# A change to a kernel

A Trainium2 kernel in Tile. Each change is traced through the code before it is run; then its result is given, and at the end why.

## The inputs

From the reference program:

~~~python
D_MODEL = 1024
BATCH = 1
SEQ = 128
DEPTH = 1
DEC_BATCH = 1
DEC_SEQ = 512
PAST_LEN = 128
GRID_W = 64
Q_BLOCK = 128
ROPE_BASE = 10000.0
NORM_EPS = 1e-6
MASK_VALUE = -1e30
LOG_FLOOR = 1e-30
N_MOD = 6
N_BRANCH = 4
BRANCH_W = 512
D_FF = 4 * D_MODEL
HGRN_HEADS = 4
HGRN_DK = 128
HGRN_DV = 128
HGRN_CHUNK = 32
SWA_HEADS = 8
SWA_KV_HEADS = 2
SWA_HEAD_DIM = 64
SWA_WINDOW = 128
MLA_HEADS = 8
MLA_Q_RANK = 256
MLA_KV_RANK = 128
MLA_NOPE = 64
MLA_ROPE = 32
MLA_V = 64
GQA_HEADS = 8
GQA_KV_HEADS = 2
GQA_HEAD_DIM = 64
D_IN = sum(w for _, w in IN_SPLITS)
kernel_name = 'hybrid_diffusion_prefix_trunk_step'
~~~

The reference program's inputs, by name, type and shape:

~~~text
x_prompt: float32 [1, 128, 1024]
x_sample: float32 [1, 512, 1024]
state_hgrn: float32 [1, 1, 2, 4, 128, 128]
cache_swa_k: float32 [1, 1, 128, 2, 64]
cache_swa_v: float32 [1, 1, 128, 2, 64]
cache_mla_ckv: float32 [1, 1, 128, 128]
cache_mla_kr: float32 [1, 1, 128, 32]
cache_gqa_k: float32 [1, 1, 128, 2, 64]
cache_gqa_v: float32 [1, 1, 128, 2, 64]
c: float32 [1, 1024]
c_ctx: float32 [1024]
w_ada: float32 [1, 1024, 6144]
b_ada: float32 [1, 6144]
norm_mix_pre: float32 [1, 1024]
norm_mix_post: float32 [1, 1024]
norm_mlp_pre: float32 [1, 1024]
norm_mlp_post: float32 [1, 1024]
w_in: float32 [1, 1024, 8608]
hgrn_lb_fwd: float32 [1, 512]
hgrn_lb_bwd: float32 [1, 512]
hgrn_norm: float32 [1, 512]
swa_sink: float32 [1, 8]
mla_q_norm: float32 [1, 256]
mla_kv_norm: float32 [1, 128]
mla_w_uq: float32 [1, 256, 768]
mla_w_ukv: float32 [1, 128, 1024]
gqa_q_norm: float32 [1, 64]
gqa_k_norm: float32 [1, 64]
w_branch: float32 [1, 4, 512, 1024]
w_out: float32 [1, 1024, 1024]
w_mlp_in: float32 [1, 1024, 4096]
w_mlp_out: float32 [1, 4096, 1024]
~~~

## The kernel

This version passes the check below. Parts that the changes do not touch are left out, as marked.

~~~python
from contextlib import ExitStack
import numpy as np
import concourse.bass as bass
import concourse.tile as tile
from concourse import mybir
from concourse._compat import with_exitstack
from concourse.masks import make_identity
F32 = mybir.dt.float32
F32R = mybir.dt.float32r
U8 = mybir.dt.uint8
AF = mybir.ActivationFunctionType
ALU = mybir.AluOpType
AX = mybir.AxisListType
PSUM = bass.MemoryType.PSUM
D = 1024
TS = 512
TP = 128
T = TS + TP
NT = T // 128
HALF = T // 2
# ... lines 21 to 24 left out
OFF = {}
_o = 0
for _n, _w in (('hq', 512), ('hff', 512), ('hfb', 512), ('hi', 512), ('hg', 512), ('sq', 512), ('sk', 128),
               ('sv', 128), ('mcq', 256), ('mckv', 128), ('mkr', 32), ('gq', 512), ('gk', 128), ('gv', 128),
               ('gates', 4096)):
# ... lines 30 to 35 stand in the diff
        inv = np.float32(10000.0) ** (-np.arange(nf, dtype=np.float32) / np.float32(nf))
        t = np.arange(TS)
        ang = np.stack([(t // 64).astype(np.float32)[:, None] * inv, (t % 64).astype(np.float32)[:, None] * inv], 1)
        cos = np.cos(ang)[:, :, None, :].repeat(2, 2)
        sin = np.sin(ang)
        sin = np.stack([sin, -sin], 2)
        both = np.stack([cos.reshape(TS, d), sin.reshape(TS, d)], 1).astype(np.float32)
        return both.reshape(4, 128, 2, d).transpose(1, 0, 2, 3)
# ... lines 44 to 54 left out
def trunk(ctx, tc, I, O):
    nc = tc.nc
    V, S, G, PE = nc.vector, nc.scalar, nc.gpsimd, nc.tensor
# ... lines 58 to 69 stand in the diff
        return pss.tile([128, 2, 512], F32, tag="sc", name="sc")
# ... lines 71 to 80 stand in the diff
        return t.rearrange(f"p ({' '.join(names)}) -> p {' '.join(names)}", **dict(zip(names, dims)))
    def small(n=512, name="tk"):
        return tk.tile([128, 512], F32, tag="tk", name=name)[:, 0:n]
    def f(ap):
        return ap.bitcast(F32)
# ... lines 86 to 92 left out
    def rest(out, src, hi):
        V.tensor_tensor(out=out, in0=src, in1=f(hi), op=ALU.subtract)
    ident = cp.tile([128, 128], F32, name="ident")
# ... lines 96 to 118 stand in the diff
    V.tensor_tensor(out=lbr, in0=vcol[:, 32:40], in1=vcol[:, 32:40], op=ALU.subtract)
    S.activation(out=lb, in_=lbr, func=AF.Exp)
    V.reciprocal(out=lbr, in_=lb)
    V.tensor_tensor(out=lb, in0=lb, in1=lbr, op=ALU.mult)
    V.tensor_tensor(out=lb, in0=lb, in1=lb, op=ALU.subtract)
    V.tensor_scalar(out=oml, in0=lb, scalar1=-1.0, scalar2=1.0, op0=ALU.mult, op1=ALU.add)
    csig = cp.tile([128, 16], F32, name="csig")
    S.activation(out=csig, in_=vcol[:, 0:16], func=AF.Sigmoid)
    cpad = cp.tile([128, 8, 32], F32, name="cpad")
    V.memset(cpad, 0.0)
    for g in range(2):
        V.tensor_tensor(out=cpad[:, :, g:g + 1], in0=csig[:, g * 8:g * 8 + 8].unsqueeze(2),
                        in1=vcol[:, g * 8:g * 8 + 8].unsqueeze(2), op=ALU.mult)
    ones12 = cp.tile([1, 32], F32, name="ones12")
# ... lines 133 to 135 left out
    V.memset(pow_half, -0.5)
    def rsqrt_mean(ssq, n, w, out):
# ... lines 138 to 182 stand in the diff
                PE.transpose(out=tp[:, k, :], in_=xn[:, 128 * kk:128 * kk + 128], identity=ident)
            tmp = small(name="ht").rearrange("p (k t) -> p k t", k=4)
# ... lines 185 to 191 left out
    def wtile(rows, k0, c0, n, nk):
        raw = wp.tile([128, 1024], F32, tag="wr", name="wr", bufs=3)
        hi = wp.tile([128, 1024], F32R, tag="wh", name="wh")
# ... lines 195 to 201 stand in the diff
        return v(hi), v(lo)
    def plain(w):
        def rows(k0, nk, c0, n):
            yield slice(0, 128), w[k0 * 128:(k0 + nk) * 128, c0:c0 + n].rearrange("(k p) n -> p k n", p=128)
        return rows
    def wgroup(rows, c0, n, k0=0, nk=8):
        per = min(nk, 1024 // (512 if n > 256 else 256))
        out = []
        for k in range(0, nk, per):
            hi, lo = wtile(rows, k0 + k, c0, n, per)
            out += [(hi[:, j], lo[:, j]) for j in range(per)]
        return out
    def t_block(w, m0, X, evac, halves=((0, HALF), (HALF, HALF)), m=128):
        nk = len(w)
        for t0, tn in halves:
            ps = mm_tile()
            for k in range(nk):
                wh, wl = w[k][0][:, m0:m0 + m], w[k][1][:, m0:m0 + m]
                a, b = X[k][0][:, t0:t0 + tn], X[k][1][:, t0:t0 + tn]
                PE.matmul(out=ps[0:m, 0:tn], lhsT=wh, rhs=a, start=(k == 0), stop=False)
# ... lines 222 to 236 stand in the diff
    for tt in range(NT):
        x = big(F32, D, name="x")
        dma(out=x, in_=x_rows(tt))
        xn = xn_all[tt // 2][:, tt % 2]
        ssq = sm.tile([128, 1], F32, tag="ssq", name="ssq")
        S.activation(out=xn, in_=x, func=AF.Square, accum_out=ssq)
# ... lines 243 to 253 stand in the diff
    V.tensor_copy(out=lev_sb, in_=lev_f)
    dma(out=win_sb, in_=I['k_win'])
    sink_b = cp.tile([128, 8], F32, name="sink_b")
    dma(out=sink_b, in_=I['swa_sink'][0].partition_broadcast(128))
    nsink = cp.tile([128, 8], F32, name="nsink")
    V.tensor_scalar(out=nsink, in0=sink_b, scalar1=-1.0, scalar2=None, op0=ALU.mult)
    OT = {}
# ... lines 261 to 270 stand in the diff
        w = wgroup(w_in, OFF['hq'] + 256 * hp, 256)
        for m in range(2):
            def ev(ps, t0, tn, m=m):
                S.activation(out=q[:, m, t0:t0 + tn], in_=ps, func=AF.Sigmoid)
                V.tensor_tensor(out=q[:, m, t0:t0 + tn], in0=q[:, m, t0:t0 + tn], in1=ps, op=ALU.mult)
            t_block(w, 128 * m, hT, ev)
        fg = big(F32, 2, 2, T, name="hf")
        kk = big(F32, 2, 2, T, name="hk")
        for d, nm in enumerate(('hff', 'hfb')):
            w = wgroup(w_in, OFF[nm] + 256 * hp, 256)
            for m in range(2):
                col = 4 * d + 2 * hp + m
                def ev(ps, t0, tn, m=m, d=d):
                    S.activation(out=fg[:, d, m, t0:t0 + tn], in_=ps, func=AF.Sigmoid)
                    S.activation(out=kk[:, d, m, t0:t0 + tn], in_=ps, func=AF.Sigmoid, scale=-1.0)
# ... lines 286 to 288 left out
                G.tensor_scalar(out=kk[:, d, m], in0=kk[:, d, m], scalar1=oml[:, col:col + 1], scalar2=1.0,
                                op0=ALU.mult, op1=ALU.mult)
# ... lines 291 to 349 stand in the diff
                dma(out=st[:, 2 * d + m, 0], in_=I['state_hgrn'][0, 0, d, hd])
        for d in range(2):
            for m in range(2):
# ... lines 353 to 359 left out
                for j, c in enumerate(need[d]):
                    PE.matmul(out=u[:, 128 * j:128 * j + 128], lhsT=kt[:, j], rhs=hV[:, c, 128 * hd:128 * hd + 128],
                              start=True, stop=True)
# ... lines 363 to 369 stand in the diff
                dma(out=O['state'][0, 0, d, hd], in_=fin)
        for c in range(5):
# ... lines 372 to 386 left out
            tp = tp_tile()
            for m in range(2):
                hd = 2 * hp + m
# ... lines 390 to 423 stand in the diff
        t2 = small(n * d, name="rt")
        xv = x.rearrange("p (n d) -> p n d", d=d)
        G.tensor_tensor(out=t2.rearrange("p (n d) -> p n d", d=d), in0=xv, in1=sin, op=ALU.mult)
        V.tensor_tensor(out=out.rearrange("p (n d) -> p n d", d=d), in0=xv, in1=cos, op=ALU.mult)
# ... lines 428 to 432 left out
    def q_evac(src, Q, hs, t0, tn, scale):
        for a in range(2):
            r, o = slice(64 * a, 64 * a + 64), slice(64 - 64 * a, 128 - 64 * a)
            hi, lo = Q[a][r, hs, t0:t0 + tn], Q[a][o, hs, t0:t0 + tn]
            S.activation(out=hi, in_=src[r], func=AF.Copy, scale=scale)
            V.scalar_tensor_tensor(out=lo, in0=src[r], scalar=scale, in1=f(hi), op0=ALU.mult, op1=ALU.subtract)
    def k_evac(src, K, k0, kn):
        for a in range(2):
# ... lines 441 to 444 left out
            rest(K[r, 2, k0:k0 + kn], src[r], hi)
    def unit(n, c, heads, qt, nk, score, pv_mm, sink=False, bands=None):
# ... lines 447 to 453 stand in the diff
            if W > 512:
                sv = sc[:, :, 0:W // 2]
                pv = Pt[:, i, 0:W].rearrange("p (a n) -> p a n", a=2)
# ... lines 457 to 478 left out
        if sink:
# ... lines 480 to 482 left out
            V.tensor_tensor(out=den, in0=den, in1=es, op=ALU.add)
        V.reciprocal(out=rden, in_=den)
# ... lines 485 to 491 stand in the diff
            for kk in range(kn):
                for i in range(2):
# ... lines 494 to 496 left out
            else:
                V.tensor_copy(out=PT[:, kt:kt + kn], in_=tp[:, 0:kn])
        o = pv_tile()
# ... lines 500 to 511 stand in the diff
        def keys_T(src, k0):
            tp = tp_tile()
# ... lines 514 to 517 left out
        for tt in range(NT):
            ps = tok_block(wk, 256, hT, tt)
            key0 = 128 * (tt + 1)
            S.activation(out=Vt[:, tt + 1], in_=ps[:, 128:256], func=AF.Copy)
# ... lines 522 to 538 stand in the diff
        x = small(w, name="tx")
# ... lines 540 to 560 left out
        PE.matmul(out=out, lhsT=Qa, rhs=Ka, start=True, stop=False)
        PE.matmul(out=out, lhsT=Qa[r], rhs=Klo[r], start=False, stop=True)
    yT = [big(F32, 4, T, name="yT") for _ in range(2)]
    def branch_rows(n, paired):
        w = I['w_branch'][0, n]
        def rows(k0, nk, c0, nn):
            if not paired:
                yield slice(0, 128), w[k0 * 128:(k0 + nk) * 128, c0:c0 + nn].rearrange("(k p) n -> p k n", p=128)
            else:
                for kv in range(2):
# ... lines 571 to 598 stand in the diff
                        V.tensor_tensor(out=y[:, t], in0=ps, in1=g[:, t], op=ALU.mult)
                    else:
                        V.tensor_tensor(out=g[:, t], in0=ps, in1=g[:, t], op=ALU.mult)
                        V.tensor_tensor(out=y[:, t], in0=y[:, t], in1=g[:, t], op=ALU.add)
                    if out is not None:
                        hi, lo = out[kk]
# ... lines 605 to 611 stand in the diff
            for j in range(4):
# ... lines 613 to 626 left out
    Q, K, Vt = gqa_like(1, 'sq', 'sk', I['cache_swa_k'][0, 0], I['cache_swa_v'][0, 0], O['swa_k'], O['swa_v'], None)
# ... lines 628 to 634 stand in the diff
    dma(out=kg_b, in_=I['gqa_k_norm'][0].partition_broadcast(128))
    Q, K, Vt = gqa_like(3, 'gq', 'gk', I['cache_gqa_k'][0, 0], I['cache_gqa_v'][0, 0], O['gqa_k'], O['gqa_v'],
# ... lines 637 to 643 stand in the diff
        qg = small(256, name="mqg")
        kg = small(128, name="mkg")
        dma(out=qg, in_=I['mla_q_norm'][0].partition_broadcast(128))
        dma(out=kg, in_=I['mla_kv_norm'][0].partition_broadcast(128))
# ... lines 648 to 666 left out
        dma(out=cc[:, 0:128], in_=I['cache_mla_ckv'][0, 0])
# ... lines 668 to 676 stand in the diff
            S.activation(out=x[:, 256:384], in_=ps[:, 256:384], func=AF.Square, accum_out=ssq[:, 1:2])
# ... lines 678 to 694 left out
            for j in range(2):
                PE.transpose(out=tp[:, j], in_=x[:, 128 * j:128 * j + 128], identity=ident)
# ... lines 697 to 705 stand in the diff
            for k in range(nk):
                raw = wp.tile([128, 1024], F32, tag="wr", name="wr", bufs=3)
                wd = 8 * (a + b)
                dma(out=raw[:, 0:wd], in_=src[k * 128:(k + 1) * 128])
                hi = wp.tile([128, 1024], F32R, tag="wh", name="wh")
# ... lines 711 to 717 left out
                parts[0].append((hi[:, 0:8 * a], lo[:, 0:8 * a]))
# ... lines 719 to 733 stand in the diff
            Qa = [Qv[:, a] for a in range(2)]
            for j in range(2):
                def ev(ps, t0, tn, j=j):
                    q_evac(ps, Qa, j, t0, tn, MS)
                t_block([(x[0], x[1]) for x in wu['uq'][0]], 128 * (2 * h4 + j), cX, ev)
# ... lines 739 to 745 stand in the diff
                    hi, lo, h2 = (QR[32 * r:32 * r + 32, e, t] for r in range(3))
# ... lines 747 to 753 stand in the diff
                S.activation(out=Vt[:, kt], in_=ps[:, 0:256], func=AF.Copy)
            for j in range(2):
                K = big(F32R, 3, T + 128, name="mK")
                def ev(ps, t0, tn):
                    k_evac(ps, K, t0, tn)
                t_block(wu['ukv'][0], 128 * (2 * h4 + j), kX, ev, halves=((0, 384), (384, 384)))
                for qt in range(5):
# ... lines 761 to 768 left out
                    def pv_mm(out, a, kt, PTa, start, stop):
                        h = 2 * j + a
# ... lines 771 to 821 stand in the diff
                r = sm.tile([128, 1], F32, tag="rstd", name="rstd")
# ... lines 823 to 830 stand in the diff
        hhi, hlo, hid = new_T(4, "hid")
# ... lines 832 to 841 stand in the diff
        for j in range(2):
            w = wgroup(w2, 512 * j, 512, k0=4 * qd, nk=4)
            for tt in range(NT):
                ps = tok_block(w, 512, hid, tt)
                ys = y2(tt)[:, 512 * j:512 * j + 512]
                if qd == 0:
# ... lines 848 to 856 stand in the diff
_FULL = {'swa_k': (1, 1, 128, 2, 64), 'swa_v': (1, 1, 128, 2, 64), 'mla_ckv': (1, 1, 128, 128),
# ... lines 858 to 862 left out
    arrays, I = {}, {}
# ... lines 864 to 867 left out
        I[name] = nc.dram_tensor(f"in_{name}", a.shape, mybir.dt.from_np(a.dtype), kind="ExternalInput").ap()
    O = {name: nc.dram_tensor(f"out_{name}", shape, F32, kind="ExternalOutput").ap() for name, shape in _OUTS}
# ... lines 870 to 873 left out
~~~

## The check

Each version is built for the chip and then run in the instruction-level simulator with its race detector on. The run must end, and the outputs must be finite and agree with the reference within bounds. A version can fail by a data race, a semaphore race, a deadlock, NaN or inf, wrong values, a read of memory that it has not written, or a refusal by the build. The simulator fills memory that was never written with NaN and refuses most reads of bytes that still belong to an earlier tile. Tile gives a tile its slot at its first write; tiles of one tag take their slots in the order in which the code first writes them, while other ready work may be reordered; a deadlock over slots is found when the kernel is built.

## Change 1, to the kernel above

~~~diff
--- before.py
+++ after.py
@@ -30,6 +30,8 @@
     OFF[_n] = _o
     _o += _w
 LEVELS = (1, 2, 4, 8, 16, 32, 64)
+SLOTS = 13
+WBUFS = 3
 def shape_constants():
     def rope(d):
         nf = d // 4
@@ -58,12 +60,14 @@
     dma = nc.sync.dma_start
     cp = ctx.enter_context(tc.tile_pool(name="cp", bufs=1))
     sm = ctx.enter_context(tc.tile_pool(name="sm", bufs=6))
-    wp = ctx.enter_context(tc.tile_pool(name="wp", bufs=4))
-    bg = ctx.enter_context(tc.tile_pool(name="bg", bufs=11))
+    wp = ctx.enter_context(tc.tile_pool(name="wp", bufs=WBUFS))
+    bg = ctx.enter_context(tc.tile_pool(name="bg", bufs=SLOTS))
     tk = ctx.enter_context(tc.tile_pool(name="tk", bufs=4))
+    mixers = ExitStack()
+    mc = mixers.enter_context(tc.tile_pool(name="mc", bufs=1))
     psm = ctx.enter_context(tc.tile_pool(name="psm", bufs=2, space=PSUM))
     pss = ctx.enter_context(tc.tile_pool(name="pss", bufs=2, space=PSUM))
-    pst = ctx.enter_context(tc.tile_pool(name="pst", bufs=1, space=PSUM))
+    pst = ctx.enter_context(tc.tile_pool(name="pst", bufs=2, space=PSUM))
     def mm_tile():
         return psm.tile([128, 512], F32, tag="mm", name="mm")
     def sc_tile():
@@ -71,10 +75,10 @@
     def tp_tile():
         return pst.tile([128, 4, 128], F32, tag="tp", name="tp")
     def pv_tile():
-        return pst.tile([128, 512], F32, tag="pv", name="pv")
-    def big(dt, *dims, name="g", pool=None):
+        return pst.tile([128, 512], F32, tag="tp", name="pv")
+    def big(dt, *dims, name="g"):
         n = int(np.prod(dims))
-        t = (pool or bg).tile([128, 2560], dt, tag="g", name=name)[:, 0:n]
+        t = bg.tile([128, 2560], dt, tag="g", name=name)[:, 0:n]
         if len(dims) == 1:
             return t
         names = "abcd"[:len(dims)]
@@ -96,23 +100,24 @@
     make_identity(nc, ident)
     def x_rows(tt):
         return I['x_sample'][0, tt * 128:(tt + 1) * 128, :] if tt < 4 else I['x_prompt'][0]
-    vrows = cp.tile([40, 128], F32, name="vrows")
+    vrows = cp.tile([44, 128], F32, name="vrows")
     for r0, n, ap in ((0, 8, I['c'].rearrange("o (k p) -> (o k) p", p=128)),
                       (8, 8, I['c_ctx'].rearrange("(k p) -> k p", p=128)),
                       (16, 8, I['norm_mix_pre'][0].rearrange("(k p) -> k p", p=128)),
                       (24, 8, I['norm_mlp_pre'][0].rearrange("(k p) -> k p", p=128)),
                       (32, 4, I['hgrn_lb_fwd'][0].rearrange("(k p) -> k p", p=128)),
-                      (36, 4, I['hgrn_lb_bwd'][0].rearrange("(k p) -> k p", p=128))):
+                      (36, 4, I['hgrn_lb_bwd'][0].rearrange("(k p) -> k p", p=128)),
+                      (40, 4, I['hgrn_norm'][0].rearrange("(k p) -> k p", p=128))):
         dma(out=vrows[r0:r0 + n], in_=ap)
-    rope_sb = cp.tile([128, 4 * 2 * 64 + 4 * 2 * 32], F32, name="rope_sb")
-    lev_sb = cp.tile([128, 7, 128], U8, name="lev_sb")
-    win_sb = cp.tile([128, 2, 128], F32, name="win_sb")
+    rope_sb = mc.tile([128, 4 * 2 * 64 + 4 * 2 * 32], F32, name="rope_sb")
+    lev_sb = mc.tile([128, 7, 128], U8, name="lev_sb")
+    win_sb = mc.tile([128, 2, 128], F32, name="win_sb")
     rope64 = rope_sb[:, 0:512].rearrange("p (t c d) -> p t c d", t=4, c=2)
     rope32 = rope_sb[:, 512:768].rearrange("p (t c d) -> p t c d", t=4, c=2)
     vt_ps = tp_tile()
-    PE.transpose(out=vt_ps[:, 0, 0:40], in_=vrows, identity=ident[0:40, 0:40])
-    vcol = cp.tile([128, 40], F32, name="vcol")
-    V.tensor_copy(out=vcol, in_=vt_ps[:, 0, 0:40])
+    PE.transpose(out=vt_ps[:, 0, 0:44], in_=vrows, identity=ident[0:44, 0:44])
+    vcol = cp.tile([128, 44], F32, name="vcol")
+    V.tensor_copy(out=vcol, in_=vt_ps[:, 0, 0:44])
     lb = cp.tile([128, 8], F32, name="lb")
     lbr = cp.tile([128, 8], F32, name="lbr")
     oml = cp.tile([128, 8], F32, name="oml")
@@ -138,45 +143,60 @@
         ms = sm.tile([128, 16], F32, tag="ms", name="ms")
         V.tensor_scalar(out=ms[:, 0:n], in0=ssq, scalar1=1.0 / w, scalar2=EPS, op0=ALU.mult, op1=ALU.add)
         G.tensor_tensor(out=out, in0=ms[:, 0:n], in1=pow_half[:, 0:n], op=ALU.pow)
-    modcol = cp.tile([128, 3, 4, 4, 2], F32, name="modcol")
-    modrow = {}
-    def ada(gr):
-        ps = pv_tile()
-        b = big(F32, 2048, name="bada")
-        dma(out=b[0:1], in_=I['b_ada'][0:1, gr * 2048:(gr + 1) * 2048])
+    modcol = cp.tile([128, 12, 4, 2], F32, name="modcol")
+    def ada_src(k, nk, p, n):
+        return I['w_ada'][0, k * 128:(k + nk) * 128, p * 512:(p + n) * 512].rearrange("(k p) c -> p k c", p=128)
+    def ada_early(pieces):
+        def load(k):
+            if k % 2 == 0:
+                load.w = big(F32, 2, 2, 512, name="wada")
+                for j, p in enumerate(pieces):
+                    dma(out=load.w[:, :, j], in_=ada_src(k, 2, p, 1))
+            return [load.w[:, k % 2, j] for j in range(2)]
+        return ada(pieces, load)
+    def ada_late(p0):
+        def load(k):
+            out = []
+            for j in range(0, 4, 2):
+                w = wp.tile([128, 1024], F32, tag="wr", name="wada2", bufs=3)
+                dma(out=w, in_=ada_src(k, 1, p0 + j, 2)[:, 0])
+                out += [w[:, 0:512], w[:, 512:1024]]
+            return out
+        return ada(range(p0, p0 + 4), load)
+    def ada(pieces, load):
+        n = len(pieces)
+        ps = pst.tile([128, 512], F32, tag="tp", name="adaps")
         for k in range(8):
-            w = big(F32, 2048, name="wada")
-            dma(out=w, in_=I['w_ada'][0, k * 128:(k + 1) * 128, gr * 2048:(gr + 1) * 2048])
-            for j in range(4):
-                PE.matmul(out=ps[32 * j:32 * j + 32, :], lhsT=cpad[:, k, :], rhs=w[:, 512 * j:512 * j + 512],
-                          start=(k == 0), stop=False, tile_position=(0, 32 * j))
-        for j in range(4):
-            PE.matmul(out=ps[32 * j:32 * j + 32, :], lhsT=ones12, rhs=b[0:1, 512 * j:512 * j + 512],
-                      start=False, stop=True, tile_position=(0, 32 * j))
-        row = cp.tile([128, 512], F32, name=f"modrow{gr}", tag="modrow", bufs=2)
-        S.activation(out=row, in_=ps, func=AF.Copy)
-        modrow[gr] = row
+            for j, w in enumerate(load(k)):
+                PE.matmul(out=ps[32 * j:32 * j + 32, :], lhsT=cpad[:, k, :], rhs=w, start=(k == 0), stop=False,
+                          tile_position=(0, 32 * j))
+        for j, p in enumerate(pieces):
+            b = small(name="bada")
+            dma(out=b[0:1], in_=I['b_ada'][0:1, p * 512:(p + 1) * 512])
+            PE.matmul(out=ps[32 * j:32 * j + 32, :], lhsT=ones12, rhs=b[0:1], start=False, stop=True,
+                      tile_position=(0, 32 * j))
+        row = small(name="modrow")
+        S.activation(out=row[0:32 * n], in_=ps[0:32 * n], func=AF.Copy)
         tp = tp_tile()
         for i in range(4):
-            PE.transpose(out=tp[:, i, :], in_=row[:, 128 * i:128 * i + 128], identity=ident)
-        for g in range(2):
-            V.tensor_copy(out=modcol[:, gr, :, :, g].rearrange("p j i -> p i j"),
-                          in_=tp.rearrange("p i (j r) -> p i j r", j=4)[:, :, :, g])
+            PE.transpose(out=tp[:, i, 0:32 * n], in_=row[0:32 * n, 128 * i:128 * i + 128],
+                         identity=ident[0:32 * n, 0:32 * n])
+        for j, p in enumerate(pieces):
+            V.tensor_copy(out=modcol[:, p], in_=tp[:, :, 32 * j:32 * j + 2])
+        return row
     def mcol(which):
-        gr, j = divmod(2 * which, 4)
-        return modcol[:, gr, j:j + 2].rearrange("p j i g -> p (j i) g")
-    def make_scale(which, gain_rows, name):
-        s = cp.tile([128, 8, 2], F32, name=name)
-        gain = vcol[:, gain_rows:gain_rows + 8].unsqueeze(2).to_broadcast([128, 8, 2])
-        V.scalar_tensor_tensor(out=s, in0=mcol(which), scalar=1.0, in1=gain, op0=ALU.add, op1=ALU.mult)
-        return s
+        return modcol[:, 2 * which:2 * which + 2].rearrange("p j i g -> p (j i) g")
+    def make_scale(s, which, gain_rows, half):
+        gain = vcol[:, gain_rows + 4 * half:gain_rows + 4 * half + 4].unsqueeze(2).to_broadcast([128, 4, 2])
+        V.scalar_tensor_tensor(out=s[:, 4 * half:4 * half + 4], in0=mcol(which)[:, 4 * half:4 * half + 4], scalar=1.0,
+                               in1=gain, op0=ALU.add, op1=ALU.mult)
     def new_T(n, name):
         his = [big(F32R, 4, T, name=name + "h") for _ in range(n // 4)]
         los = [big(F32R, 4, T, name=name + "l") for _ in range(n // 4)]
         return his, los, [(his[k // 4][:, k % 4], los[k // 4][:, k % 4]) for k in range(n)]
-    def to_hT(xn, tt, scale, shift, his, los):
+    def to_hT(xn, tt, scale, shift, his, los, k4s=(0, 1)):
         g = 0 if tt < 4 else 1
-        for k4 in range(2):
+        for k4 in k4s:
             tp = tp_tile()
             for k in range(4):
                 kk = 4 * k4 + k
@@ -195,7 +215,10 @@
         lo = wp.tile([128, 1024], F32R, tag="wl", name="wl")
         v = lambda t: t[:, 0:nk * n].rearrange("p (k n) -> p k n", k=nk)
         for part, src in rows(k0, nk, c0, n):
-            dma(out=v(raw)[part], in_=src)
+            dst = v(raw)[part]
+            if len(src.shape) < 3 or len(dst.shape) < 3:
+                dst = dst.rearrange("p (a d) -> p a d", d=src.shape[-1])
+            dma(out=dst, in_=src)
         m = nk * n
         copy_r(G, hi[:, 0:m], raw[:, 0:m])
         rest(lo[:, 0:m], raw[:, 0:m], hi[:, 0:m])
@@ -222,15 +245,24 @@
                 PE.matmul(out=ps[0:m, 0:tn], lhsT=wh, rhs=b, start=False, stop=False)
                 PE.matmul(out=ps[0:m, 0:tn], lhsT=wl, rhs=a, start=False, stop=(k == nk - 1))
             evac(ps[0:m, 0:tn], t0, tn)
-    def tok_block(w, n, X, tt):
+    def tok_block(w, n, X, tt, ps=None, start=True, stop=True):
         nk = len(w)
-        ps = mm_tile()
+        ps = mm_tile() if ps is None else ps
         for k in range(nk):
             a, b = X[k][0][:, 128 * tt:128 * tt + 128], X[k][1][:, 128 * tt:128 * tt + 128]
-            PE.matmul(out=ps[:, 0:n], lhsT=a, rhs=w[k][0], start=(k == 0), stop=False)
+            PE.matmul(out=ps[:, 0:n], lhsT=a, rhs=w[k][0], start=(start and k == 0), stop=False)
             PE.matmul(out=ps[:, 0:n], lhsT=a, rhs=w[k][1], start=False, stop=False)
-            PE.matmul(out=ps[:, 0:n], lhsT=b, rhs=w[k][0], start=False, stop=(k == nk - 1))
+            PE.matmul(out=ps[:, 0:n], lhsT=b, rhs=w[k][0], start=False, stop=(stop and k == nk - 1))
         return ps
+    def tok_group(rows, c0, n, X, halfway=lambda half: None):
+        a, b, c = sc_tile(), sc_tile(), mm_tile()
+        banks = [a[:, 0], a[:, 1], b[:, 0], b[:, 1], c]
+        for half in range(2):
+            halfway(half)
+            w = wgroup(rows, c0, n, k0=4 * half, nk=4)
+            for tt in range(NT):
+                tok_block(w, n, X[4 * half:4 * half + 4], tt, ps=banks[tt], start=(half == 0), stop=(half == 1))
+        return banks
     w_in = plain(I['w_in'][0])
     h_hi, h_lo, hT = new_T(8, "hT")
     xn_all = [big(F32, 2, D, name="xn01"), big(F32, 2, D, name="xn23"), big(F32, 1, D, name="xn4")]
@@ -243,11 +275,17 @@
         r = sm.tile([128, 1], F32, tag="rstd", name="rstd")
         rsqrt_mean(ssq, 1, D, r)
         V.tensor_scalar(out=xn, in0=x, scalar1=r, scalar2=None, op0=ALU.mult)
-    ada(0)
-    s1 = make_scale(1, 16, "s1")
+    s1 = cp.tile([128, 8, 2], F32, name="s1")
     sh1 = mcol(0)
+    hV = big(F32, NT, 512, name="hV")
+    def early(half):
+        ada_early((half, 2 + half))
+        make_scale(s1, 1, 16, half)
+        for tt in range(NT):
+            to_hT(xn_all[tt // 2][:, tt % 2], tt, s1, sh1, h_hi, h_lo, (half,))
+    hv_ps = tok_group(w_in, OFF['hi'], 512, hT, early)
     for tt in range(NT):
-        to_hT(xn_all[tt // 2][:, tt % 2], tt, s1, sh1, h_hi, h_lo)
+        S.activation(out=hV[:, tt], in_=hv_ps[tt], func=AF.Copy)
     dma(out=rope_sb, in_=I['k_rope'])
     lev_f = big(F32, 7, 128, name="lev_f")
     dma(out=lev_f, in_=I['k_lev'])
@@ -261,10 +299,10 @@
     def new_o(n):
         his, los, X = new_T(4, "o")
         OT[n] = (his[0], los[0], X)
-    def o_evac(n, c0, cn, t0, src):
-        hi = OT[n][0][:, c0:c0 + cn, t0:t0 + 128]
+    def o_evac(n, c, t0, src):
+        hi = OT[n][0][:, c, t0:t0 + 128]
         S.activation(out=hi, in_=src, func=AF.Copy)
-        rest(OT[n][1][:, c0:c0 + cn, t0:t0 + 128], src, hi)
+        rest(OT[n][1][:, c, t0:t0 + 128], src, hi)
     def hgrn_project(hp):
         qa = big(F32, 4, T, name="qA")
         q = qa[:, 0:2]
@@ -291,59 +329,49 @@
             V.tensor_scalar(out=fg[:, d], in0=fg[:, d], scalar1=LOG_FLOOR, scalar2=None, op0=ALU.max)
         return qa, fg, kk
     def hgrn_core(hp, qa, fg, kk, hV, hG, hx):
-        N = 2 * T
         fl = lambda t: t.rearrange("p m t -> p (m t)")
         q = qa[:, 0:2]
         A = fl(qa[:, 2:4]).rearrange("p (i t) -> p i t", t=128)
-        QPt = big(F32, 2, 2, T, name="QP", pool=hx)
+        QPt = hx.tile([128, 2, 2, T], F32, tag="QP", name="QP")
         QP = [QPt[:, d] for d in range(2)]
         for d in range(2):
             V.tensor_tensor(out=QP[d], in0=q, in1=fg[:, d], op=ALU.mult)
         KR = [kk[:, d] for d in range(2)]
-        P = [fl(fg[:, d]) for d in range(2)]
-        pt = big(F32, 2, 1280, name="Pt", pool=hx)
-        groups = ((0, 8), (8, 2))
-        for i0, n in groups:
+        P = [[fg[:, d, m] for m in range(2)] for d in range(2)]
+        for m in range(2):
             sc = sc_tile()
             L = sc.rearrange("p a (b t) -> p (a b) t", t=128)
-            for i in range(n):
-                m, c = divmod(i0 + i, 5)
+            for c in range(5):
                 for d in range(2):
-                    PE.matmul(out=L[:, i, :], lhsT=KR[d][:, m, 128 * c:128 * c + 128],
+                    PE.matmul(out=L[:, c, :], lhsT=KR[d][:, m, 128 * c:128 * c + 128],
                               rhs=q[:, m, 128 * c:128 * c + 128], start=(d == 0), stop=(d == 1))
-            V.tensor_tensor(out=A[:, i0:i0 + n], in0=L[:, 0:n], in1=ident.unsqueeze(1).to_broadcast([128, n, 128]),
+            V.tensor_tensor(out=A[:, 5 * m:5 * m + 5], in0=L[:, 0:5], in1=ident.unsqueeze(1).to_broadcast([128, 5, 128]),
                             op=ALU.mult)
-        off = 0
         for li, h in enumerate(LEVELS):
-            for i0, n in groups:
+            nb = 64 // h
+            nn = T // (2 * h)
+            for m in range(2):
                 sc = sc_tile()
                 L = sc.rearrange("p a (b t) -> p (a b) t", t=128)
-                for i in range(n):
-                    m, c = divmod(i0 + i, 5)
-                    for d in range(2):
-                        sel = 1 - d
+                for d in range(2):
+                    sel = 1 - d
+                    for c in range(5):
                         rhs = QP[d][:, m, 128 * c:128 * c + 128].rearrange("p (n a h) -> p n a h", a=2, h=h)[:, :, sel]
-                        out = L[:, i].rearrange("p (n a h) -> p n a h", a=2, h=h)[:, :, sel]
+                        out = L[:, c].rearrange("p (n a h) -> p n a h", a=2, h=h)[:, :, sel]
                         PE.matmul(out=out, lhsT=KR[d][:, m, 128 * c:128 * c + 128], rhs=rhs, start=True, stop=True)
-                V.copy_predicated(out=A[:, i0:i0 + n], mask=lev_sb[:, li:li + 1].to_broadcast([128, n, 128]),
-                                  data=L[:, 0:n])
-            nn = N // (2 * h)
-            newP = []
-            for d in range(2):
-                pv = P[d].rearrange("p (n a) -> p n a", a=2)
-                qv = fl(QP[d]).rearrange("p (n a h) -> p n a h", a=2, h=h)
-                kv = fl(KR[d]).rearrange("p (n a h) -> p n a h", a=2, h=h)
-                s, o = 1 - d, d
-                bc = lambda x: x.unsqueeze(2).to_broadcast([128, nn, h])
-                V.tensor_tensor(out=qv[:, :, s], in0=qv[:, :, s], in1=bc(pv[:, :, o]), op=ALU.mult)
-                G.tensor_tensor(out=kv[:, :, o], in0=kv[:, :, o], in1=bc(pv[:, :, s]), op=ALU.mult)
-                np_ = pt[:, d, off:off + nn]
-                V.tensor_tensor(out=np_, in0=pv[:, :, 0], in1=pv[:, :, 1], op=ALU.mult)
-                newP.append(np_)
-            off += nn
-            P = newP
+                for d in range(2):
+                    pv = P[d][m].rearrange("p (n a h) -> p n a h", a=2, h=h)[:, :, :, (h - 1) * d]
+                    qv = QP[d][:, m].rearrange("p (n a h) -> p n a h", a=2, h=h)
+                    kv = KR[d][:, m].rearrange("p (n a h) -> p n a h", a=2, h=h)
+                    s, o = 1 - d, d
+                    bc = lambda x: x.unsqueeze(2).to_broadcast([128, nn, h])
+                    V.tensor_tensor(out=qv[:, :, s], in0=qv[:, :, s], in1=bc(pv[:, :, o]), op=ALU.mult)
+                    G.tensor_tensor(out=kv[:, :, o], in0=kv[:, :, o], in1=bc(pv[:, :, s]), op=ALU.mult)
+                    V.tensor_tensor(out=pv[:, :, d], in0=pv[:, :, 0], in1=pv[:, :, 1], op=ALU.mult)
+                V.copy_predicated(out=A[:, 5 * m:5 * m + 5], mask=lev_sb[:, li:li + 1].to_broadcast([128, 5, 128]),
+                                  data=L[:, 0:5])
         need = {0: [0, 1, 2, 4], 1: [3, 2, 1, 4]}
-        st = big(F32, 4, 4, 128, name="St", pool=hx)
+        st = hx.tile([128, 4, 4, 128], F32, tag="St", name="St")
         for d in range(2):
             for m in range(2):
                 hd = 2 * hp + m
@@ -363,7 +391,7 @@
                 s0 = st[:, 2 * d + m]
                 for j in range(3):
                     c = need[d][j]
-                    V.scalar_tensor_tensor(out=s0[:, j + 1], in0=s0[:, j], scalar=P[d][:, 5 * m + c:5 * m + c + 1],
+                    V.scalar_tensor_tensor(out=s0[:, j + 1], in0=s0[:, j], scalar=P[d][m][:, 128 * c + 127 * d:128 * c + 127 * d + 1],
                                            in1=u[:, 128 * j:128 * j + 128], op0=ALU.mult, op1=ALU.add)
                 fin = small(128, name="fin")
                 S.activation(out=fin, in_=u[:, 384:512], func=AF.Copy)
@@ -390,34 +418,27 @@
                 V.scalar_tensor_tensor(out=on[:, m], in0=po[:, 128 * m:128 * m + 128], scalar=r[:, m:m + 1],
                                        in1=hG[:, c, 128 * hd:128 * hd + 128], op0=ALU.mult, op1=ALU.mult)
                 PE.transpose(out=tp[:, m], in_=on[:, m], identity=ident)
-            o_evac(0, 2 * hp, 2, 128 * c, tp[:, 0:2])
-    with tc.tile_pool(name="hx", bufs=3) as hx:
-        hV = big(F32, NT, 512, name="hV")
-        w = wgroup(w_in, OFF['hi'], 512)
-        for tt in range(NT):
-            ps = tok_block(w, 512, hT, tt)
-            S.activation(out=hV[:, tt], in_=ps, func=AF.Copy)
+            for m in range(2):
+                hd = 2 * hp + m
+                gain = vcol[:, 40 + hd:41 + hd]
+                hi, lo = (OT[0][i][:, hd, 128 * c:128 * c + 128] for i in range(2))
+                S.activation(out=hi, in_=tp[:, m], func=AF.Copy, scale=gain)
+                V.scalar_tensor_tensor(out=lo, in0=tp[:, m], scalar=gain, in1=f(hi), op0=ALU.mult, op1=ALU.subtract)
+    with tc.tile_pool(name="hx", bufs=1) as hx:
         qfk = hgrn_project(0)
-        hn_b = small(name="hn_b")
-        dma(out=hn_b, in_=I['hgrn_norm'][0].partition_broadcast(128))
         hG = big(F32, NT, 512, name="hG")
-        w = wgroup(w_in, OFF['hg'], 512)
-        for tt in range(NT):
-            ps = tok_block(w, 512, hT, tt)
-            S.activation(out=hG[:, tt], in_=ps, func=AF.Sigmoid)
-            V.tensor_tensor(out=hG[:, tt], in0=hG[:, tt], in1=ps, op=ALU.mult)
-            G.tensor_tensor(out=hG[:, tt], in0=hG[:, tt], in1=hn_b, op=ALU.mult)
+        for c2 in range(2):
+            w = wgroup(w_in, OFF['hg'] + 256 * c2, 256)
+            for tt in range(NT):
+                ps = tok_block(w, 256, hT, tt)
+                g = hG[:, tt, 256 * c2:256 * c2 + 256]
+                S.activation(out=g, in_=ps[:, 0:256], func=AF.Sigmoid)
+                V.tensor_tensor(out=g, in0=g, in1=ps[:, 0:256], op=ALU.mult)
         new_o(0)
         hgrn_core(0, *qfk, hV, hG, hx)
         qfk = hgrn_project(1)
         hgrn_core(1, *qfk, hV, hG, hx)
-    scope = {}
-    def open_scope(name):
-        if scope:
-            scope.pop('ctx').close()
-        scope['ctx'] = ExitStack()
-        scope['at'] = scope['ctx'].enter_context(tc.tile_pool(name=name, bufs=2))
-    open_scope("at1")
+    at = mixers.enter_context(tc.tile_pool(name="at", bufs=2))
     def rope(x, n, d, tt, table, out, perm=False):
         cos = table[:, tt, 0].unsqueeze(1).to_broadcast([128, n, d])
         sin = table[:, tt, 1].unsqueeze(1).to_broadcast([128, n, d])
@@ -447,7 +468,7 @@
         negm = sm.tile([128, 2], F32, tag="negm", name="negm")
         den = sm.tile([128, 2], F32, tag="den", name="den")
         rden = sm.tile([128, 2], F32, tag="rden", name="rden")
-        Pt = scope['at'].tile([128, 2, 640], F32, tag="P", name="P")
+        Pt = at.tile([128, 2, 640], F32, tag="P", name="P")
         W = nk * 128
         for i in range(2):
             sc = sc_tile()
@@ -485,7 +506,7 @@
         for i in range(2):
             G.tensor_scalar(out=Pt[:, i, 0:W], in0=Pt[:, i, 0:W], scalar1=rden[:, i:i + 1], scalar2=1.0,
                             op0=ALU.mult, op1=ALU.mult)
-        PT = scope['at'].tile([128, 5, 2, 128], F32, tag="PT", name="PT")
+        PT = at.tile([128, 5, 2, 128], F32, tag="PT", name="PT")
         for j, kt in enumerate(range(0, nk, 2)):
             kn = min(2, nk - kt)
             tp = tp_tile().rearrange("p (k i) t -> p k i t", i=2)
@@ -500,12 +521,12 @@
         for kt in range(nk):
             for a in range(2):
                 pv_mm(o[64 * a:64 * a + 64, 0:128], a, kt, PT[:, kt, a], kt == 0, kt == nk - 1)
-        o_evac(n, c, 1, 128 * qt, o[:, 0:128].unsqueeze(1))
+        o_evac(n, c, 128 * qt, o[:, 0:128])
     def gqa_like(n, qn, kn, ck, cv, ok, ov_, norm):
         new_o(n)
         Q = [big(F32R, 4, T, name=f"Q{a}") for a in range(2)]
         K = big(F32R, 3, T + 128, name="K")
-        Vt = scope['at'].tile([128, 6, 128], F32, tag="Vt", name="Vt", bufs=1)
+        Vt = mc.tile([128, 6, 128], F32, tag="Vt", name="Vt")
         ctxk = small(128, name="ctxk")
         dma(out=ctxk, in_=ck.rearrange("t k d -> t (k d)"))
         dma(out=Vt[:, 0], in_=cv.rearrange("t k d -> t (k d)"))
@@ -522,17 +543,23 @@
             if tt == 4:
                 dma(out=ov_, in_=Vt[:, 5])
             keys_T(prepare(tt, ps, 2, norm and norm[1], ok), key0)
-        wq = wgroup(w_in, OFF[qn], 512)
-        for tt in range(NT):
-            ps = tok_block(wq, 512, hT, tt)
-            x = prepare(tt, ps, 8, norm and norm[0], None)
-            xp = small(name="qperm")
-            S.activation(out=xp.rearrange("p (j a d) -> p a j d", j=4, a=2), in_=x.rearrange("p (a j d) -> p a j d", a=2, j=4),
-                         func=AF.Copy)
-            tp = tp_tile()
-            for j in range(4):
-                PE.transpose(out=tp[:, j], in_=xp[:, 128 * j:128 * j + 128], identity=ident)
-            q_evac(tp, Q, slice(0, 4), 128 * tt, 128, 0.125)
+        def q_cols(c0, j2):
+            def rows(k0, nk, _, n):
+                src = I['w_in'][0, k0 * 128:(k0 + nk) * 128, c0:c0 + 512].rearrange(
+                    "(k p) (a j d) -> p k j a d", p=128, a=2, j=4)
+                for k in range(nk):
+                    for j in range(2):
+                        yield (slice(0, 128), k, slice(128 * j, 128 * j + 128)), src[:, k, 2 * j2 + j]
+            return rows
+        for j2 in range(2):
+            wq = wgroup(q_cols(OFF[qn], j2), 0, 256)
+            for tt in range(NT):
+                ps = tok_block(wq, 256, hT, tt)
+                x = prepare(tt, ps, 4, norm and norm[0], None)
+                tp = tp_tile()
+                for j in range(2):
+                    PE.transpose(out=tp[:, j], in_=x[:, 128 * j:128 * j + 128], identity=ident)
+                q_evac(tp[:, 0:2], Q, slice(2 * j2, 2 * j2 + 2), 128 * tt, 128, 0.125)
         return Q, K, Vt
     def prepare(tt, ps, nh, gain, dram):
         w = nh * 64
@@ -571,28 +598,25 @@
                     r0 = kv * 256 + k0 * 64
                     yield slice(64 * kv, 64 * kv + 64), w[r0:r0 + nk * 64, c0:c0 + nn].rearrange("(k p) n -> p k n", p=64)
         return rows
-    def gate_group(n, c4, dst):
-        w = wgroup(w_in, OFF['gates'] + n * 1024 + c4 * 512, 512)
-        for m in range(4):
-            def ev(ps, t0, tn, m=m):
-                S.activation(out=dst(m)[:, t0:t0 + tn], in_=ps, func=AF.Sigmoid)
-            t_block(w, 128 * m, hT, ev)
-    def merge(n, paired, sig=None, out=None):
+    def gates(n):
+        sig = [big(F32, 4, T, name="sig") for _ in range(2)]
+        for c2 in range(4):
+            w = wgroup(w_in, OFF['gates'] + n * 1024 + c2 * 256, 256)
+            for m in range(2):
+                def ev(ps, t0, tn, kk=2 * c2 + m):
+                    S.activation(out=sig[kk // 4][:, kk % 4, t0:t0 + tn], in_=ps, func=AF.Copy)
+                t_block(w, 128 * m, hT, ev)
+            if c2 % 2:
+                g = sig[c2 // 2]
+                S.activation(out=g, in_=g, func=AF.Sigmoid)
+        return sig
+    def merge(n, paired, sig, out=None):
         rows = branch_rows(n, paired)
         for c2 in range(4):
-            if sig is None:
-                w = wgroup(w_in, OFF['gates'] + n * 1024 + c2 * 256, 256)
             wb = wgroup(rows, c2 * 256, 256, nk=4)
             for m in range(2):
                 kk = 2 * c2 + m
-                if sig is None:
-                    g = scope['at'].tile([128, T], F32, tag="gt", name="gt")
-                    def ev(ps, t0, tn, g=g):
-                        S.activation(out=g[:, t0:t0 + tn], in_=ps, func=AF.Sigmoid)
-                    t_block(w, 128 * m, hT, ev)
-                else:
-                    g = sig[kk // 4][:, kk % 4]
-                y = yT[kk // 4][:, kk % 4]
+                g, y = sig[kk // 4][:, kk % 4], yT[kk // 4][:, kk % 4]
                 def ev(ps, t0, tn, kk=kk, g=g, y=y):
                     t = slice(t0, t0 + tn)
                     if n == 0:
@@ -605,7 +629,7 @@
                         S.activation(out=hi[:, t], in_=y[:, t], func=AF.Copy)
                         rest(lo[:, t], y[:, t], hi[:, t])
                 t_block(wb, 128 * m, OT[n][2], ev)
-    merge(0, False)
+    merge(0, False, gates(0))
     def run_gqa(n, Q, K, Vt, tiles, sink, bands):
         for qt in range(5):
             ks = tiles(qt)
@@ -628,7 +652,7 @@
     swa_tiles = lambda qt: [5] if qt == 4 else [0] + [b + 1 for b in range(max(0, qt - 1), min(4, qt + 2))]
     swa_bands = lambda qt: {0: (256, 1, False), 1: (128, 0, True), 2: (128, 0, True), 3: (128, 0, False), 4: None}[qt]
     run_gqa(1, Q, K, Vt, swa_tiles, True, swa_bands)
-    merge(1, True)
+    merge(1, True, gates(1))
     qg_b = cp.tile([128, 64], F32, name="qg_b")
     kg_b = cp.tile([128, 64], F32, name="kg_b")
     dma(out=qg_b, in_=I['gqa_q_norm'][0].partition_broadcast(128))
@@ -637,7 +661,7 @@
                         (qg_b, kg_b))
     full_tiles = lambda qt: [5] if qt == 4 else [0, 1, 2, 3, 4]
     run_gqa(3, Q, K, Vt, full_tiles, False, lambda qt: None)
-    merge(3, True)
+    merge(3, True, gates(3))
     def mla():
         n = 2
         MS = 96.0 ** -0.5
@@ -668,9 +692,9 @@
         dma(out=cc[:, 128:160], in_=I['cache_mla_kr'][0, 0])
         ckv_T(cc[:, 0:128], 0)
         kr_T(cc[:, 128:160], 0)
-        w = wgroup(w_in, OFF['mcq'], 416)
+        banks = tok_group(w_in, OFF['mcq'], 416, hT)
         for tt in range(NT):
-            ps = tok_block(w, 416, hT, tt)
+            ps = banks[tt]
             x = small(name="mtx")
             ssq = sm.tile([128, 2], F32, tag="ssq2", name="ssq2")
             S.activation(out=x[:, 0:256], in_=ps[:, 0:256], func=AF.Square, accum_out=ssq[:, 0:1])
@@ -697,9 +721,7 @@
             hi = cq[:, 0, :, 128 * tt:128 * tt + 128]
             S.activation(out=hi, in_=tp[:, 0:2], func=AF.Copy)
             rest(cq[:, 1, :, 128 * tt:128 * tt + 128], tp[:, 0:2], hi)
-        sig = [big(F32, 4, T, name="sig") for _ in range(2)]
-        for c4 in range(2):
-            gate_group(n, c4, lambda m: sig[c4][:, m])
+        sig = gates(n)
         wu = {}
         for nm, src, nk, a, b in (('uq', I['mla_w_uq'][0], 2, 64, 32), ('ukv', I['mla_w_ukv'][0], 1, 64, 64)):
             parts = ([], [])
@@ -719,15 +741,18 @@
                 parts[1].append((hi[:, 8 * a:8 * (a + b)], lo[:, 8 * a:8 * (a + b)]))
             wu[nm] = parts
         new_o(n)
-        qr = scope['at'].tile([128, NT, 256], F32, tag="qr", name="qr", bufs=1)
+        qv = big(F32, 2560, name="qv")
+        qrs = qv[:, 0:1024].rearrange("p (t c) -> p t c", t=4)
+        qrp = small(256, name="qrp")
+        qr = [qrs[:, tt] for tt in range(4)] + [qrp]
         for tt in range(NT):
             ps = tok_block(wu['uq'][1], 256, cX, tt)
             if tt < 4:
                 x = small(256, name="qtx")
                 S.activation(out=x, in_=ps[:, 0:256], func=AF.Copy)
-                rope(x, 8, 32, tt, rope32, qr[:, tt])
+                rope(x, 8, 32, tt, rope32, qr[tt])
             else:
-                S.activation(out=qr[:, tt], in_=ps[:, 0:256], func=AF.Copy)
+                S.activation(out=qr[tt], in_=ps[:, 0:256], func=AF.Copy)
         for h4 in range(2):
             Q = [big(F32R, 4, T, name="mQ")]
             Qv = Q[0].rearrange("p (a j) t -> p a j t", a=2)
@@ -739,7 +764,7 @@
             QR = big(F32R, 4, T, name="QR")
             for tt in range(NT):
                 tp = tp_tile()
-                PE.transpose(out=tp[:, 0], in_=qr[:, tt, 128 * h4:128 * h4 + 128], identity=ident)
+                PE.transpose(out=tp[:, 0], in_=qr[tt][:, 128 * h4:128 * h4 + 128], identity=ident)
                 for e in range(4):
                     src = tp[32 * e:32 * e + 32, 0]
                     t = slice(128 * tt, 128 * tt + 128)
@@ -747,7 +772,7 @@
                     S.activation(out=hi, in_=src, func=AF.Copy, scale=MS)
                     S.activation(out=h2, in_=src, func=AF.Copy, scale=MS)
                     V.scalar_tensor_tensor(out=lo, in0=src, scalar=MS, in1=f(hi), op0=ALU.mult, op1=ALU.subtract)
-            Vt = scope['at'].tile([128, 6, 256], F32, tag="mV", name="mV", bufs=1)
+            Vt = qv[:, 1024:2560].rearrange("p (t c) -> p t c", t=6)
             wv = [(x[0][:, 256 * h4:256 * h4 + 256], x[1][:, 256 * h4:256 * h4 + 256]) for x in wu['ukv'][1]]
             for kt in range(6):
                 ps = tok_block(wv, 256, kX, kt)
@@ -771,51 +796,56 @@
                         PE.matmul(out=out, lhsT=Vt[:, ks[kt], 64 * h:64 * h + 64], rhs=PTa, start=start, stop=stop)
                     unit(n, 2 * h4 + j, (0, 1), qt, len(ks), score, pv_mm)
         return sig
-    open_scope("at2")
-    sig = mla()
-    y_hi, y_lo, yX = new_T(8, "yX")
-    merge(2, False, sig, yX)
-    scope['ctx'].close()
-    ada(1)
-    ada(2)
-    mx = ctx.enter_context(tc.tile_pool(name="mx", bufs=2))
-    def gate_rows(gr, j0, post):
-        gpost = mx.tile([128, D], F32, tag="xn", name="gpost")
+    def gate_rows(row, j0, post):
+        gpost = big(F32, D, name="gpost")
         dma(out=gpost, in_=post.partition_broadcast(128))
-        t = big(F32, 2, D, name=f"G{gr}")
+        t = big(F32, 2, D, name="G")
         for g in range(2):
             for j in range(2):
                 ps = mm_tile()
                 r = 32 * (j0 + j) + g
-                PE.matmul(out=ps, lhsT=ident[:, r:r + 1].to_broadcast([128, 128]), rhs=modrow[gr], start=True, stop=True)
+                PE.matmul(out=ps, lhsT=ident[:, r:r + 1].to_broadcast([128, 128]), rhs=row, start=True, stop=True)
                 V.tensor_tensor(out=t[:, g, 512 * j:512 * j + 512], in0=ps, in1=gpost[:, 512 * j:512 * j + 512], op=ALU.mult)
         return t
-    G1 = gate_rows(1, 0, I['norm_mix_post'][0])
-    s2 = make_scale(4, 24, "s2")
+    sig = mla()
+    G1 = gate_rows(ada_late(4), 0, I['norm_mix_post'][0])
+    G2 = gate_rows(ada_late(8), 2, I['norm_mlp_post'][0])
+    s2 = cp.tile([128, 8, 2], F32, name="s2")
     sh2 = mcol(3)
-    x1t = [big(F32, 2, D, name="x1") for _ in range(2)] + [mx.tile([128, 1, D], F32, tag="x1e", name="x1e", bufs=1)]
-    y2t = [big(F32, 2, D, name="y2") for _ in range(2)] + [mx.tile([128, 1, D], F32, tag="y2e", name="y2e", bufs=1)]
-    x1 = lambda tt: x1t[tt // 2][:, tt % 2]
-    y2 = lambda tt: y2t[tt // 2][:, tt % 2]
+    for half in range(2):
+        make_scale(s2, 4, 24, half)
+    y_hi, y_lo, yX = new_T(8, "yX")
+    merge(2, False, sig, yX)
+    mixers.close()
+    mx = ctx.enter_context(tc.tile_pool(name="mx", bufs=2))
+    def rows_of(tag):
+        t = [big(F32, 2, D, name=tag) for _ in range(2)] + [mx.tile([128, 1, D], F32, tag=tag, name=tag, bufs=1)]
+        return lambda tt: t[tt // 2][:, tt % 2]
+    x1 = rows_of("x1")
     wo = plain(I['w_out'][0])
-    for tt in range(NT):
-        dma(out=x1(tt), in_=x_rows(tt))
     h_hi, h_lo, hT = new_T(8, "h2T")
-    def finish(y, tt, Grow, out):
-        ssq = sm.tile([128, 1], F32, tag="ssq", name="ssq")
-        junk = mx.tile([128, D], F32, tag="xn", name="junk")
-        S.activation(out=junk, in_=y, func=AF.Square, accum_out=ssq)
+    def finish_half(y, tt, j, Grow, ssq):
+        c = slice(512 * j, 512 * j + 512)
+        junk = mx.tile([128, 512], F32, tag="junk", name="junk", bufs=1)
+        S.activation(out=junk, in_=y[:, c], func=AF.Square, accum_out=ssq[:, j:j + 1])
+        V.tensor_tensor(out=y[:, c], in0=y[:, c], in1=Grow[:, 0 if tt < 4 else 1, c], op=ALU.mult)
+    def finish(y, ssq, x):
         r = sm.tile([128, 1], F32, tag="rstd", name="rstd")
-        rsqrt_mean(ssq, 1, D, r)
-        V.scalar_tensor_tensor(out=y, in0=y, scalar=r, in1=Grow[:, 0 if tt < 4 else 1], op0=ALU.mult, op1=ALU.mult)
-        V.tensor_tensor(out=out, in0=x1(tt), in1=y, op=ALU.add)
+        V.tensor_tensor(out=r, in0=ssq[:, 0:1], in1=ssq[:, 1:2], op=ALU.add)
+        rsqrt_mean(r, 1, D, r)
+        for j in range(2):
+            c = slice(512 * j, 512 * j + 512)
+            V.scalar_tensor_tensor(out=y[:, c], in0=y[:, c], scalar=r, in1=x[:, c], op0=ALU.mult, op1=ALU.add)
+    ssqs = cp.tile([128, 2, NT, 2], F32, name="ssqs")
     for j in range(2):
-        w = wgroup(wo, 512 * j, 512)
+        banks = tok_group(wo, 512 * j, 512, yX)
         for tt in range(NT):
-            ps = tok_block(w, 512, yX, tt)
-            S.activation(out=y2(tt)[:, 512 * j:512 * j + 512], in_=ps, func=AF.Copy)
+            S.activation(out=x1(tt)[:, 512 * j:512 * j + 512], in_=banks[tt], func=AF.Copy)
+            finish_half(x1(tt), tt, j, G1, ssqs[:, 0, tt])
             if j == 1:
-                finish(y2(tt), tt, G1, x1(tt))
+                x = mx.tile([128, D], F32, tag="x", name="x", bufs=1)
+                dma(out=x, in_=x_rows(tt))
+                finish(x1(tt), ssqs[:, 0, tt], x)
                 ssq = sm.tile([128, 1], F32, tag="ssq", name="ssq")
                 xn = mx.tile([128, D], F32, tag="xn", name="xn")
                 S.activation(out=xn, in_=x1(tt), func=AF.Square, accum_out=ssq)
@@ -823,8 +853,8 @@
                 rsqrt_mean(ssq, 1, D, r)
                 V.tensor_scalar(out=xn, in0=x1(tt), scalar1=r, scalar2=None, op0=ALU.mult)
                 to_hT(xn, tt, s2, sh2, h_hi, h_lo)
-    G2 = gate_rows(2, 2, I['norm_mlp_post'][0])
     w1, w2 = plain(I['w_mlp_in'][0]), plain(I['w_mlp_out'][0])
+    y2 = rows_of("y2")
     NQ = 8
     for qd in range(NQ):
         w = wgroup(w1, qd * 512, 512)
@@ -832,10 +862,9 @@
         for m in range(4):
             hi, lo = hid[m]
             def ev(ps, t0, tn, hi=hi, lo=lo):
-                r = mx.tile([128, HALF], F32, tag="relu", name="relu")
-                S.activation(out=r, in_=ps, func=AF.Relu)
-                sq = mx.tile([128, HALF], F32, tag="relu2", name="relu2")
-                V.tensor_tensor(out=sq, in0=r, in1=r, op=ALU.mult)
+                sq = mx.tile([128, HALF], F32, tag="relu2", name="relu2", bufs=3)
+                S.activation(out=sq, in_=ps, func=AF.Relu)
+                V.tensor_tensor(out=sq, in0=sq, in1=sq, op=ALU.mult)
                 S.activation(out=hi[:, t0:t0 + tn], in_=sq, func=AF.Copy)
                 rest(lo[:, t0:t0 + tn], sq, hi[:, t0:t0 + tn])
             t_block(w, 128 * m, hT, ev)
@@ -848,9 +877,14 @@
                     S.activation(out=ys, in_=ps, func=AF.Copy)
                 else:
                     V.tensor_tensor(out=ys, in0=ps, in1=ys, op=ALU.add)
-                if qd == NQ - 1 and j == 1:
-                    finish(y2(tt), tt, G2, y2(tt))
-                    dma(out=O['y_sample'][0, tt * 128:(tt + 1) * 128, :] if tt < 4 else O['y_prompt'][0], in_=y2(tt))
+                if qd == NQ - 1:
+                    finish_half(y2(tt), tt, j, G2, ssqs[:, 1, tt])
+                    if j == 1:
+                        finish(y2(tt), ssqs[:, 1, tt], x1(tt))
+                        dst = O['y_sample'][0, tt * 128:(tt + 1) * 128, :] if tt < 4 else O['y_prompt'][0]
+                        for jj in range(2):
+                            c = slice(512 * jj, 512 * jj + 512)
+                            dma(out=dst[:, c], in_=y2(tt)[:, c])
 _OUTS = (('y_prompt', (1, 128, 1024)), ('y_sample', (1, 512, 1024)), ('state', (1, 1, 2, 4, 128, 128)),
          ('swa_k', (128, 128)), ('swa_v', (128, 128)), ('mla_ckv', (128, 128)), ('mla_kr', (128, 32)),
          ('gqa_k', (128, 128)), ('gqa_v', (128, 128)))
~~~

### Trace

**Step 1. Hunks in order.**
- Constants SLOTS = 13 and WBUFS = 3.
- Pools: `wp` 4→WBUFS, `bg` 11→SLOTS; new `mc`; `pst` two slots of tag "tp", shared with pv.
- `big` loses `pool`.
- `vrows`/`vcol` grow to 44 for the hgrn gain; rope, lev and win move to `mc`.
- `ada` splits into `ada_early`/`ada_late`, with `modcol` indexed by piece; `make_scale` and `to_hT` work by halves.
- `wtile` reshapes its DMA destination.
- `tok_block` takes a bank; `tok_group` is new.
- `hV` is built through `tok_group`; `o_evac` takes one column.
- `hgrn_core`: P in place, per m, `hx` with bufs=1.
- hG by 256 columns; one `at` pool.
- `q_cols` permutes in the weight load.
- `gates`/`merge` are rewritten.
- mla: `tok_group`, `qv`, `qrp`.
- Tail: `finish_half`/`finish`, `rows_of`, MLP buffers, split output DMA.

**Step 2. PSUM banks.** psm 2, pss 2 × 2 banks, pst 2: eight in all, the whole memory. `tok_group` takes both sc tiles (4 banks) and one mm tile. Its `halfway` runs `ada`, which takes "adaps" and then a transpose tile, both of tag "tp". The adaps tile ends its life at the copy to `row`, so two slots suffice. Five banks hold five accumulations, one per tt, with `start=(start and k == 0)` only in half 0. No two groups share a bank, so no start clears another's bits.

**Step 3. ada indices.** Half h takes pieces h and 2+h. `mcol(0)` covers pieces 0 and 1, `mcol(1)` covers 2 and 3. `make_scale(s1, 1, 16, half)` reads columns 4h to 4h+3, which is piece 2+h; `to_hT` with `(half,)` needs the shift in piece h. Both are written just before by `V.tensor_copy(out=modcol[:, p], ...)`, shape [128,4,2]. `row[0:64]` is written from `ps[0:64]`, and each 32-row quadrant has its own start. The late calls cover 4..7 and 8..11; `sh2 = mcol(3)` is pieces 6,7, `make_scale(s2, 4, ...)` is 8,9, and G2 uses rows j0=2 of 8..11, pieces 10,11. All indices agree.

**Step 4. Does in-place P hold the right product?** At h=1 the view has positions 0 for both d. For d=0 the product goes to a=0, offset 0, the block's first element. For d=1 it goes to a=1, offset h-1, the block's last. At h=2, d=1 reads offset 1 of each half, the previous last elements. After h=64 the chunk product sits at 128c + 127d, which `P[d][m][:, 128 * c + 127 * d:...]` reads. At h=64, nn = 640/128 = 5. The multiply into qv, which reads the half that is overwritten, is traced before the overwrite, and Tile orders the write after that read; GpSimd's multiply into kv reads the other half, `pv[:, :, s]`. This closes.

**Step 5. New operands.** `q_cols` yields a three-part index, so `v(raw)[part]` is [128,128] and is rearranged to (a d) with d=64, matching `src[:, k, j]` of [128,2,64]. The gain in `scale=gain` is `vcol[:, 40 + hd:41 + hd]`, a [128,1] operand written by the 44-column copy. For `Vt = qv[:, 1024:2560]`, 6·256 = 1536 fits exactly; h4=1 rewrites it after h4=0's reads, which Tile orders by access.

**Step 6. SBUF space.** While `at` is open, in bytes: bg 13·10240 = 133120; wp 9·4096 = 36864; tk 8192; mc 3072+896+1024+3072 = 8064; at 4·5120 = 20480. Together 206720. The printed cp tiles give about 3.7 KB, so near 210.5 KB plus `sm`, against about 212,800. The old at2 phase sums to 112640+45056+8192+31744+12736 = 210368 plus the same `sm`. The new total is about a hundred bytes larger; some `sm` tags are left out, so the total cannot be finished, but a refusal looks unlikely.

**Step 7. bg slots.** In the out-projection: yX 4, G1, G2, x1 2, h2T 4 make 12; in the MLP: h2T 4, x1 2, y2 2, G2 1, hid 2 make 11. Thirteen holds both.

**Step 8. wp slots: who holds more than three wh tiles?** `hi = wp.tile([128, 1024], F32R, tag="wh", name="wh")` has no own bufs, so wh and wl now have three slots each. In `wgroup`, `per = min(nk, 1024 // (512 if n > 256 else 256))`.
- n=256, nk=8: per 4, 2 tiles.
- `tok_group`, n=512 or 416, nk=4: per 2, 2 tiles.
- merge, nk=4, n=256: 1 tile.
- mla `wu`: uq nk=2 and ukv nk=1, 3 tiles held, with no other wh user among the printed lines until mla ends; exactly full.
- `w = wgroup(w2, 512 * j, 512, k0=4 * qd, nk=4)`: 2 tiles.
- `w = wgroup(w1, qd * 512, 512)`: default nk=8, n=512, per 2, so k = 0,2,4,6: **4 tiles**.

The last was legal with four slots and is an unchanged context line in the diff.

**Step 9. Can the fourth w1 tile get a slot?** Take qd=0. Tiles A (k 0,1), B (k 2,3) and C (k 4,5) fill the three slots once the w_out tiles are released. Tile E (k 6,7) is first written by `copy_r(G, hi[:, 0:m], raw[:, 0:m])` and needs A, B or C released.

A is read by `t_block(w, 128 * m, hT, ev)` for every m = 0..3, since `for k in range(nk)` runs over all eight k in each block. Its release therefore waits for the m=3 matmuls. Block m=0, first half, runs k=0..5 and then needs E at k=6.

Could other ready work free A? The second half of m=0 can take the second mm slot and also stops at k=6. Block m=1 needs a third mm bank, and psm has two, each freed only by an evacuation after k=7. So m=3 cannot reach its reads of A, under any reordering.

The cycle is: E's write waits on A's release; A's release waits on m=3; m=3 waits on an mm bank; the bank waits on k=6 of m=0; that waits on E. The wl tiles form the same cycle.

**Step 10. Remaining places.** `finish_half` writes both ssq columns of `ssqs` before `finish` reads them at j=1. `row` for G1 and G2 is a `small` tile consumed by `gate_rows` before the next `ada_late` writes its own, with four tk slots. Neither adds a fault.

**Step 11. Weighing.** The w1 load needs four live wh and four live wl tiles in a pool of three, and this holds on every schedule. Tile finds a slot deadlock when the kernel is built, before any values exist. The space total is the only rival and grows by roughly a hundred bytes. The forecast is a deadlock over the wh/wl slots at the first MLP group.

Verdict before the run: it deadlocks (chance of passing: 3 in 100).

### Result

The version deadlocked.

~~~text
DeadlockException: Deadlock detected!
Tile wh_11384 (needed by I-11387, InstTensorScalarPtr from kernel.py::92) is waiting for a slot of tag 'wh' (without tag= or offset=, a tile's tag is its name) of pool 'wp' (bufs=3); all of that tag's slots are held by wh_11366, wh_11372, wh_11378.
Tile wr_11713 (needed by I-11716, InstDMACopy from kernel.py::221) is waiting for a slot of tag 'wr' (without tag= or offset=, a tile's tag is its name) of pool 'wp' (bufs=3); all of that tag's slots are held by wr_11383, wr_11631, wr_11637.
Tile mm_11451 (needed by I-11452, InstMatmult from kernel.py::244) is waiting for a slot of tag 'mm' (without tag= or offset=, a tile's tag is its name) of pool 'psm' (bufs=2); all of that tag's slots are held by mm_11391, mm_11421.
If the tiles on a line above must be live at the same time, raise bufs= for their tag or give some of them another tag.
  line 904, in kernel: with tile.TileContext(nc) as tc:
~~~

## Trying a fix

Steps 8 and 9 found it: `wh_11384` is the fourth w1 tile, the three `wh` slots are full, and `mm_11451` waits behind both `mm` banks. The repair must fit three slots; 256-column loads need two tiles and leave `WBUFS` and `SLOTS` alone.

~~~diff
--- before.py
+++ after.py
@@ -858,7 +858,8 @@
     NQ = 8
     for qd in range(NQ):
-        w = wgroup(w1, qd * 512, 512)
         hhi, hlo, hid = new_T(4, "hid")
         for m in range(4):
+            if m % 2 == 0:
+                w = wgroup(w1, qd * 512 + 128 * m, 256)
             hi, lo = hid[m]
             def ev(ps, t0, tn, hi=hi, lo=lo):
@@ -868,5 +869,5 @@
                 S.activation(out=hi[:, t0:t0 + tn], in_=sq, func=AF.Copy)
                 rest(lo[:, t0:t0 + tn], sq, hi[:, t0:t0 + tn])
-            t_block(w, 128 * m, hT, ev)
+            t_block(w, 128 * (m % 2), hT, ev)
         for j in range(2):
             w = wgroup(w2, 512 * j, 512, k0=4 * qd, nk=4)
~~~

Each load now makes two tiles of four k each. Blocks m=0 and m=1 can finish with those and release them before the next load needs its second tile; the w2 load also needs two. Columns 128·(m % 2) inside each half select the same weights. No space is added, but the total of step 6 stays close to the limit, and values from the rewritten parts have not yet been checked. Chance of passing: 84 in 100.

The patched version passed the check.

The run confirms that two-tile w1 loads fit the pool and that outputs agree within bounds; the patched version was not run on a chip. The patch cures the fault for the check and adds no wait beyond the slots. It gives up the single 512-column w1 load, so the second tile of each second load must wait for a release. No other printed load exceeds three `wh` tiles; `wu` in `mla` fills them exactly.

## Why change 1 failed

The deciding rule comes from the code and the message: tiles of one tag that must be live together may not outnumber its `bufs`. Before the change, `bufs=4` of pool `wp` protected the unchanged w1 load, whose four `wh` and four `wl` tiles just fitted.

On a chip. The build stops while the instructions are being ordered, so no program exists and nothing reaches a chip.

The trace in hindsight. Step 8 decided it by the count on an unchanged line, and step 9 followed the cycle through both `mm` slots. The message names no `wl` tile, so the parallel cycle over `wl` in step 9 rests on the arithmetic; in the patched version that group, too, needs only two `wl` tiles. Recounted without padding, and with 64 bytes assumed on both sides for `pow_half`, whose line is left out, the space total in step 6 is 206720 + 3744 = 210464 bytes before `sm`, 96 above the old 210368. The patched version keeps these pools and passed, which settles that doubt for the checker. Steps 6 and 9 touch left-out lines (some `sm` tags, the body of `copy_r`), but the finding does not depend on them.

To carry over. When a change lowers `bufs` of a pool, count for every caller, unchanged lines included, how many tiles of each tag that takes the pool's number must be live at once, each until its last reader, and compare that with the new number.
